# A change to a kernel

A Trainium2 kernel in raw Bass. Each change is traced through the code before it is run; then its result is given, and at the end why.

## The inputs

From the reference program:

~~~python
D_MODEL = 1024
BATCH = 1
SEQ = 512
DEPTH = 2
DEC_BATCH = 8
DEC_SEQ = 4
PAST_LEN = 256
PAGE_SIZE = 128
N_A_LAYERS = DEPTH // 2
N_B_LAYERS = DEPTH - N_A_LAYERS
RET_HEADS = 6
RET_DK = 128
RET_DV = 128
RET_W = RET_HEADS * RET_DV
RET_CHUNK = 128
ROPE_BASE = 10000.0
FOX_HEADS = 12
FOX_HD = 64
FOX_W = FOX_HEADS * FOX_HD
FOX_QBLOCK = 128
FORGET_BIAS = 3.0
MEM_LEN = 256
MEM_HEADS = 4
MEM_HD = 64
MEM_W = MEM_HEADS * MEM_HD
MIX_W = RET_W + MEM_W
IN_A_W = 4 * RET_W + MEM_W
IN_B_W = FOX_W + MEM_W
KV_SHARED_W = 2 * FOX_W + FOX_HEADS
N_GROUPS = 4
EXPERTS_PER_GROUP = 8
TOP_K_IN_GROUP = 2
D_EXPERT = 256
DEEPNORM_ALPHA = (2 * DEPTH) ** 0.25
DEEPNORM_BETA = (8 * DEPTH) ** -0.25
LN_EPS = 1e-5
HEAD_NORM_EPS = 1e-6
kernel_name = 'yoco_retention_fox_hmoe_step'
F32 = jnp.float32
~~~

The reference program's inputs, by name, type and shape:

~~~text
x_prompt: float32 [1, 512, 1024]
x_sample: float32 [8, 4, 1024]
mem_prompt: float32 [1, 256, 1024]
state_ret: float32 [1, 8, 6, 128, 128]
cache_fox_k: float32 [20, 128, 12, 64]
cache_fox_v: float32 [20, 128, 12, 64]
cache_fox_logf: float32 [20, 128, 12]
cache_mem_k: float32 [2, 8, 256, 4, 64]
cache_mem_v: float32 [2, 8, 256, 4, 64]
page_table: int32 [8, 2]
w_in_a: float32 [1, 1024, 3328]
w_in_b: float32 [1, 1024, 1024]
w_kv_shared: float32 [1024, 1548]
b_forget: float32 [12]
w_o: float32 [2, 1024, 1024]
w_mem_kv: float32 [2, 1024, 512]
ln1_g: float32 [2, 1024]
ln1_b: float32 [2, 1024]
ln2_g: float32 [2, 1024]
ln2_b: float32 [2, 1024]
w_group: float32 [2, 1024, 4]
b_group: float32 [2, 4]
w_route: float32 [2, 4, 1024, 8]
b_route: float32 [2, 4, 8]
w_up: float32 [2, 4, 8, 1024, 512]
w_down: float32 [2, 4, 8, 256, 1024]
~~~

## The kernel

This version passes the check below. Parts that the changes do not touch are left out, as marked.

~~~python
from contextlib import ExitStack
import numpy as np
import concourse.bass as bass
from concourse import mybir
F32 = mybir.dt.float32
F32R = mybir.dt.float32r
I32 = mybir.dt.int32
U32 = mybir.dt.uint32
ALU = mybir.AluOpType
ACT = mybir.ActivationFunctionType
AX = mybir.AxisListType
P = 128
D = 1024
KD = D // P
SEQ, DB, DS = 512, 8, 4
NS = DB * DS
NT = SEQ // P + 1
ST = NT - 1
ROWS = [P] * ST + [NS]
TOK = SEQ + NS
LAYERS = 2
RH, RD = 6, 128
RW = RH * RD
FH, FD = 12, 64
FW = FH * FD
MH, MD, ML = 4, 64, 256
MW = MH * MD
PG, PAGE = 2, 128
NG, EG = 4, 8
NE = NG * EG
# ... lines 31 to 33 left out
SLOTS = 64
XB = (4, 2, 4, 2)
PAIRS = NE // 2
MORE = 16
FAR = 4096
STEPS = [SLOTS + P * k for k in range(4)]
NEG = -1.0e30
CONST = {}
# ... lines 42 to 50 stand in the diff
    f = np.float32
    c = np.zeros((P, CW), f)
    def put(name, a):
        lo, hi = CONST[name]
        a = np.asarray(a, f)
        c[:a.shape[0], lo:hi] = a.reshape(a.shape[0], hi - lo)
# ... lines 57 to 59 left out
    def power(h, n):
        return np.exp((lg[h] * np.asarray(n, f)).astype(f)).astype(f)
# ... lines 62 to 65 left out
    put("iota", np.tile(i, (P, 1)))
    diff = i[None, :] - i[:, None]
    put("decay", np.stack([np.where(diff >= 0, power(h, np.maximum(diff, 0)), 0) for h in range(RH)], 1))
    put("qdecay", np.stack([np.tile(power(h, i + 1), (P, 1)) for h in range(RH)], 1))
    put("kdecay", np.stack([power(h, P - 1 - i) for h in range(RH)], 1))
    same = (t[:, None] // DS) == (t[None, :] // DS)
# ... lines 72 to 81 stand in the diff
    b = np.zeros((P, 60), f)
    b[:, 28:32] = 1
    put("batch_s", b)
    valid = i[:, None] < np.array(ROWS)[None, :]
    token = i[:, None] + P * np.arange(NT)[None, :]
    put("token", np.tile((token - FAR) * valid, (1, 2)))
# ... lines 88 to 90 left out
    put("turn", np.tile(np.where(e % 2, 1, -1), (P, 1)))
    put("first", np.tile(np.where(e % 2, SLOTS, SLOTS - 1), (P, 1)))
    r = i % 32
    put("mem_head", np.tile((r[:, None] // DS == np.arange(MH)[None, :]) & (r[:, None] < MH * DS), (1, 2)))
    put("steps", np.tile(np.array(STEPS), (P, 1)))
    pos = np.concatenate([np.arange(SEQ), PG * PAGE + t % DS]).astype(f)
    half = RD // 2
# ... lines 98 to 104 left out
def build(nc, x_prompt, x_sample, mem_prompt, state_ret, cache_fox_k, cache_fox_v, cache_fox_logf, cache_mem_k,
# ... lines 106 to 111 left out
    def S(name):
        if name not in sems:
            sems[name] = ctx.enter_context(nc.semaphore(name))
        return sems[name]
    with ctx:
        where = {}
# ... lines 118 to 123 left out
        x_rows_t, x_cols_t, mix_t = sb("x_rows", NT * D), sb("x_cols", KD * TOK), sb("mix_cols", KD * TOK)
        const_t = sb("const", CW)
        big = sb("expert_weights", 4 * 3072)
        ring = sb("weight_ring", 3 * 3072)
        work = sb("work", 2 * NT * RW)
        mem_kv_t, mem_kt_t = sb("mem_kv", 2 * 2 * 512), sb("mem_kt", 2 * 2 * ML)
# ... lines 130 to 137 left out
        ps = ctx.enter_context(nc.psum_tensor("ps", [P, 8 * 512], F32))
# ... lines 139 to 141 left out
        def view(t, at, *shape, rows=(0, P)):
            n = int(np.prod(shape))
            v = t[rows[0]:rows[1], at:at + n]
            if len(shape) == 2:
                v = v.rearrange("p (a b) -> p a b", a=shape[0])
            elif len(shape) == 3:
                v = v.rearrange("p (a b c) -> p a b c", a=shape[0], b=shape[1])
            return v
        def C(name, rows=P):
            lo, hi = CONST[name]
            return const_t[0:rows, lo:hi]
        def bank(b, lo=0, hi=512, rows=(0, P)):
            return ps[rows[0]:rows[1], b * 512 + lo:b * 512 + hi]
# ... lines 155 to 158 left out
        ident = C("ident")
        memkv = view(mem_kv_t, 0, 2, 2, 512)
        memkt = view(mem_kt_t, 0, 2, 2, ML)
        qT = view(big, 0, 6, TOK)
        kT = view(big, 6 * TOK, 6, TOK)
        V = view(big, 12 * TOK, NT, RW)
        free0 = 12 * TOK + NT * RW
        state_p = view(big, free0, RH, P)
# ... lines 167 to 177 stand in the diff
        rope_v = view(work, 0, 4, TOK)
        mem_rows = view(work, NT * RW, 2, D)
# ... lines 180 to 186 stand in the diff
            at[0] += int(np.prod(shape))
            assert at[0] <= 900
            return v
        stats, mv, rstd = sm(NT, 12), sm(NT, 2), sm(NT)
        hstats, hmv, hrs = sm(RH, 6), sm(NT * RH, 2), sm(NT * RH)
# ... lines 192 to 199 left out
        eps_ln, eps_hn = sm(1), sm(1)
# ... lines 201 to 242 left out
        wo_v = view(ring, 0, KD, D)
        wo_r, wo_lo = view(big_r, 0, KD, D), view(ring_r, 0, KD, D)
        mix_r = [view(big_r, KD * D + KD * P * k, KD, P) for k in range(2)]
        MX_lo = view(mix_lo, 0, KD, TOK)
# ... lines 247 to 252 stand in the diff
        hid = view(work, 3 * D + 256, DE)
        hid_cols = view(work, 4 * D, 2, P)
# ... lines 255 to 258 left out
        yg = [view(work, 0, 2, D), view(big, 0, 2, D)]
        yg1 = [view(big, 2 * D * i, 2, D) for i in range(NT)]
# ... lines 261 to 270 left out
        first, s10, b10, p10 = [view(work, 365 + 10 * k, 10) for k in range(4)]
# ... lines 272 to 275 left out
        sums = [view(work, 1284 + 48 * k, 48) for k in range(2)]
# ... lines 277 to 281 left out
        earlier = view(work, 1880, 2, NE)
# ... lines 283 to 289 left out
        before = view(work, 7136, MORE, NE)
# ... lines 291 to 310 left out
        PC_AT = [(6 * P, 10 * P), (2 * P, 6 * P), (0, 2 * P)]
# ... lines 312 to 335 left out
        def _(sp):
            def mem_weights(n):
                sp.dma_start(mem_w0[n], cols(w_mem_kv[0], MW * n, MW * n + MW)).then_inc(S(f"mkv_w{n}"), 16)
            lo, hi = CONST["ident"]
            sp.dma_start(const_t[:, lo:hi], consts[:, lo:hi]).then_inc(S("mem_in"), 16)
# ... lines 341 to 345 left out
            def ln_params(p):
                if p:
                    sp.wait_ge(S("x_ready"), NT * p)
                g, b = ((ln1_g, ln1_b), (ln2_g, ln2_b))[p % 2]
                sp.dma_start(ln_t[:, 0:D], g[p // 2:p // 2 + 1, :].partition_broadcast(P)).then_inc(S("ln_in"), 16)
                sp.dma_start(ln_t[:, D:2 * D], b[p // 2:p // 2 + 1, :].partition_broadcast(P)).then_inc(S("ln_in"), 16)
            def output_weights(l):
                sp.wait_ge(S("fm_mm"), 2 if l == 0 else 10)
                if l:
                    sp.wait_ge(S("tok_done"), 2)
                for half in range(2):
                    sp.dma_start(wo_v[:, :, 512 * half:512 * half + 512], cols(w_o[l], 512 * half, 512 * half + 512)) \
                        .then_inc(S("wo_in"), 16)
                s = S("route_in")
                sp.dma_start(wr[:, :, 0:NG], w_group[l].rearrange("(k p) g -> p k g", p=P)).then_inc(s, 16)
# ... lines 361 to 363 left out
                sp.dma_start(biasr[:, 0:NG], b_group[l:l + 1, :].partition_broadcast(P)).then_inc(s, 16)
                sp.dma_start(biasr[:, NG:], b_route[l:l + 1].rearrange("a g e -> a (g e)").partition_broadcast(P)) \
# ... lines 366 to 372 stand in the diff
                    sp.dma_start(mkc[:, b], cache_mem_k[l, b].rearrange("(t p) h d -> p t (h d)", p=P)) \
                        .then_inc(S("mk_in"), 16)
            def mem_values(l):
                sp.wait_ge(S("tok_done"), l + 1)
# ... lines 377 to 392 stand in the diff
                for b in range(2):
                    down_weights(l, b, b)
                sp.wait_ge(S("rt_mm"), NT * (l + 1))
# ... lines 396 to 403 stand in the diff
                        sp.wait_ge(S("down_done"), r * 2 + (PAIRS * l + q - 1))
                        for b in (2 * q, 2 * q + 1):
                            down_weights(l, r * 4 + b, b)
# ... lines 407 to 419 left out
                sp.wait_ge(S("down_done"), PAIRS * (l + 1))
            def expert_rows(l, i):
                if i == 0:
                    sp.wait_ge(S("y_out"), 16 * PAIRS * (l + 1))
                    sp.wait_ge(S("rows_done"), l + 1)
# ... lines 425 to 431 stand in the diff
                sp.dma_start(fnb[:, h % 2, :], minus_sums[h:h + 1, :].partition_broadcast(P)) \
# ... lines 433 to 439 left out
            sp.dma_start(view(work, 0, 4 * TOK), rope).then_inc(S("rope_in"), 16)
            chunk(1)
            mem_weights(1)
            sp.dma_start(const_t[:, hi:], consts[:, hi:]).then_inc(S("tables"), 16)
            sp.dma_start(bf_b, b_forget.rearrange("(a h) -> a h", a=1).partition_broadcast(P)).then_inc(S("tables"), 16)
            sp.dma_start(pages[0:1, :], page_table.rearrange("b g -> (b g)").rearrange("(a n) -> a n", a=1)) \
                .then_inc(S("tables"), 16)
            for m in range(2, CH_S):
                chunk(m)
# ... lines 449 to 458 stand in the diff
            experts(0)
# ... lines 460 to 472 left out
            sp.wait_ge(S("tables"), 48)
# ... lines 474 to 506 left out
        def _(pool):
# ... lines 508 to 548 left out
            def mem_outputs(l):
                pool.wait_ge(S("mkv_ev"), (4, 7)[l])
# ... lines 551 to 563 stand in the diff
            for n in range(DB * PG):
                pg = pool.value_load(pages[0:1, n:n + 1], min_val=0, max_val=cache_fox_k.shape[0] - 1)
# ... lines 566 to 572 left out
            pool.dma_start(fox_v_p[0].rearrange("(t p) h d -> p t (h d)", p=P), V[:, 0:ST]).then_inc(S("kv_out"), 16)
            pool.dma_start(fox_v_s.rearrange("b t h d -> (b t) (h d)"), V[0:NS, ST]).then_inc(S("kv_out"), 16)
            pool.wait_ge(S("f_step"), 5)
            pool.dma_start(fox_f_p[0].rearrange("(t p) h -> p t h", p=P), logf[:, 0:ST]).then_inc(S("small_out"), 16)
            pool.dma_start(fox_f_s.rearrange("b t h -> (b t) h"), logf[0:NS, ST]).then_inc(S("small_out"), 16)
# ... lines 578 to 582 left out
            for h in range(FH):
                f = slice(64 * (h % 2), 64 * (h % 2) + 64)
                nc.gpsimd.tensor_copy(qbd[f, h // 2, :, DS * h:DS * h + DS],
                                      qT[f, h // 2, SEQ:TOK].rearrange("p (b t) -> p b t", b=DB)).then_inc(S("qbd"), 1)
# ... lines 587 to 589 left out
            nc.gpsimd.tensor_tensor(cq_rows[0:NS, :, 0:QR].rearrange("p b (h t) -> p b h t", t=DS),
                                    by_row(cq[0:NS, ST, :].unsqueeze(1).unsqueeze(3), NS, DB, FH, DS),
                                    by_row(token, NS, DB, FH, DS), ALU.mult).then_inc(S("qbd"), 1)
            nc.gpsimd.tensor_copy(own_row[0:NS].rearrange("p b (h t) -> p b h t", t=DS),
                                  by_row(token, NS, DB, FH, DS)).then_inc(S("qbd"), 1)
            nc.gpsimd.tensor_copy(negc_rows[0:NS].rearrange("p (h t) -> p h t", t=DS),
                                  by_row(negc[0:NS, ST, :].unsqueeze(2), NS, FH, DS)).then_inc(S("qbd"), 1)
            pool.wait_ge(S("qbd"), FH + 3)
            nc.gpsimd.tensor_copy(negp_rows.rearrange("p g b (h t) -> p (g b h) t", t=DS),
                                  by_row(negp.rearrange("p g c -> p (g c)").unsqueeze(2), P, PG * DB * FH, DS)) \
                .then_inc(S("qbd"), 1)
            dispatch(1)
            pool.wait_ge(S("x_out"), 16 * NT)
# ... lines 603 to 610 stand in the diff
            def keep_clock(b, n):
                lo = CONST["decay"][0]
                for _ in range(n):
                    mm(bank(b), ident, const_t[:, lo:lo + 512], start=True, stop=True)
# ... lines 615 to 646 left out
            def mem_logits(l, i):
                n0 = ST * l
                if n0 + i >= 2:
                    pe.wait_ge(S("mp_e"), n0 + i - 1)
                for h in range(MH):
                    f = slice(64 * (h % 2), 64 * (h % 2) + 64)
                    o = ML * (h // 2)
                    last = mm(bank(2 * (i % 2) + h % 2, o, o + ML), mqT[f, h // 2, P * i:P * i + P],
                              memkt[f, l, h // 2, :], start=True, stop=True)
                last.then_inc(S("mp_l"), 1)
            def mem_prompt_attention(l):
                n0 = ST * l
                def turn(i):
# ... lines 660 to 766 left out
            def project_and_route(l):
# ... lines 768 to 792 left out
                mm(ranks[:, 4:5], C("ones"), cnt[:, 3:4], start=False, stop=True).then_inc(S("rank_mm"), 1)
# ... lines 794 to 802 left out
            def turn_rows():
                for half in range(2):
                    for k in range(4):
# ... lines 806 to 821 stand in the diff
                    pe.wait_ge(S("xg_in"), r * 32 + (16 * (s + q) + 32))
                    turn_rows().then_inc(S("xg_free"), 1)
                pe.wait_ge(S("hid"), r * 2 + (s + q + 1))
                for f in range(2):
                    last = tr(bank(1, P * f, P * f + P), hid_f[:, :, f], ident)
                last.then_inc(S("hid_tr"), 1)
# ... lines 828 to 841 stand in the diff
                s = l * PAIRS
                if l == 0:
                    pe.sem_inc(S("xg_free"), 1)
# ... lines 845 to 855 stand in the diff
                pe.wait_ge(S("places"), 4 * l + 4)
# ... lines 857 to 946 left out
            def front(n):
                for j in range(2):
# ... lines 949 to 954 left out
                    last.then_inc(S("rsc"), 1)
                for j in range(2):
                    if n:
                        pe.wait_ge(S("rkd"), 2 * (n - 1) + j + 1)
# ... lines 959 to 961 left out
                    last.then_inc(S("rkt"), 1)
            def back(n):
                for j in range(2):
                    u = 2 * n + j
                    pe.wait_ge(S("rsm"), u + 1)
                    if n:
                        pe.wait_ge(S("rcp"), u - 1)
                        pe.wait_ge(S("rst"), u - 1)
                    for h in range(3 * j, 3 * j + 3):
# ... lines 971 to 976 stand in the diff
                    for h in range(3 * j, 3 * j + 3):
                        o = P * (h % 3)
                        last = mm(bank(6 + j, o, o + P), kd[n % 2][:, h, :], V[:, n, P * h:P * h + P], start=True,
# ... lines 980 to 1034 stand in the diff
                    o = 2048 + 1024 * (i % 2) + n * h
                    last = tr(ps[:, o:o + n], R[0:n, i, P * h:P * h + P], ident[0:n, 0:n])
# ... lines 1037 to 1209 left out
            def own_logits(p):
# ... lines 1211 to 1220 left out
                for r in range(2):
                    mm(o[r], own_row[0:NS, 2 * p + r, :], C("causal_s", NS), start=False, stop=True,
                       skip_group_check=True)
            def page_logits(p, g):
# ... lines 1225 to 1228 left out
                for h in range(6):
                    for r in range(2):
                        mm(o[r], qbd[:, h, 2 * p + r, :], fkT[(m + r) % 4][:, h, :], start=False, stop=False,
                           skip_group_check=True)
# ... lines 1233 to 1259 left out
            for q in range(GR):
# ... lines 1261 to 1263 left out
                for c0, c1, bk in ((0, 512, 4 + 2 * (q % 2)), (512, FW, 5 + 2 * (q % 2))):
                    mm(bank(bk, 0, c1 - c0), fs_p[0:NS, q, PG, :], V[0:NS, ST, c0:c1], start=True, stop=False,
                       skip_group_check=True)
                    for b in (2 * q, 2 * q + 1):
                        r0 = 64 * (b % 2)
                        for g in range(PG):
                            last = mm(bank(bk, 0, c1 - c0, rows=(r0, r0 + QR)), fs_p[:, q, g, r0:r0 + QR],
                                      fvc[PG * b + g][:, c0:c1], start=False, stop=(g == PG - 1),
                                      skip_group_check=True)
# ... lines 1273 to 1281 left out
            mem_prompt_attention(1)
            mem_sample_attention(1)
# ... lines 1284 to 1294 stand in the diff
                        pe.wait_ge(S("yg_ev"), 2 * (i - 2) + half + 1)
                    for j in range(2):
                        last = mm(bank(b, rows=(0, n)), ident[0:n, 0:n], yg1[i][0:n, j, 512 * half:512 * half + 512],
# ... lines 1298 to 1300 left out
        def _(act):
# ... lines 1302 to 1426 left out
            def experts(l):
# ... lines 1428 to 1449 left out
                with act.If(more > 0):
                    with act.Fori(0, more) as x:
# ... lines 1452 to 1457 left out
                        for half in range(2):
                            last = af(yb[:, 512 * half:512 * half + 512], bank(4 + half), ACT.Copy,
                                      scale=wslot[:, bass.ds(x + PAIRS, 1)])
# ... lines 1461 to 1498 left out
            def queries(n, dst, scale):
                act.wait_ge(S("fm_mm"), n + 1)
                o = 1024 * (n % 2) + FM0
                af(dst, ps[:, o:o + TOK], ACT.Copy, scale=scale).then_inc(S("fm_ev"), 1)
# ... lines 1503 to 1505 left out
            def decayed_keys(n):
                for j in range(2):
                    act.wait_ge(S("rkt"), 2 * n + j + 1)
                    if n >= 2:
                        act.wait_ge(S("rkv"), 2 * (n - 2) + j + 1)
                    for h in range(3 * j, 3 * j + 3):
                        o = P * (h % 3)
                        last = af(kd[n % 2][:, h, :], bank(2 + j, o, o + P), ACT.Copy, scale=C("kdecay")[:, h:h + 1])
                    last.then_inc(S("rkd"), 1)
# ... lines 1515 to 1544 stand in the diff
                    .then_inc(S("tk_cp"), 1)
# ... lines 1546 to 1666 left out
        def _(dve):
            v = nc.vector
            count = [0]
            def link(ins):
                count[0] += 1
                ins.then_inc(S("dve_c"), 1)
                dve.wait_ge(S("dve_c"), count[0])
            def bc(ap, shape):
                return ap.broadcast_to(shape)
# ... lines 1676 to 1819 left out
                v.tensor_tensor(ohs4[:, :, t], oh4[:, :, t], by_choice(C("turn"), n, NE), ALU.mult)
                v.tensor_tensor(th4[:, :, t], oh4[:, :, t], by_choice(C("first"), n, NE), ALU.mult)
# ... lines 1822 to 1934 left out
            def combine():
                for i in range(NT):
                    n = ROWS[i]
                    dve.wait_ge(S(f"yg_in{i % 2}"), 16 * (i // 2 + 1))
                    link(v.scalar_tensor_tensor(X[0:n, i], X[0:n, i], ALPHA, yg[i % 2][0:n, 0], ALU.mult, ALU.add))
                    v.tensor_tensor(X[0:n, i], X[0:n, i], yg[i % 2][0:n, 1], ALU.add).then_inc(S("yg_used"), 1)
# ... lines 1941 to 1948 left out
            def last_norms():
# ... lines 1950 to 1956 stand in the diff
                            y = yg1[i][0:n, :, 512 * half:512 * half + 512]
# ... lines 1958 to 1988 left out
            for h in range(2 * RH):
# ... lines 1990 to 1996 left out
                ins.then_inc(S("rope_ev"), 1)
                dve.wait_ge(S("rope_ev"), h + 1)
# ... lines 1999 to 2002 left out
            lg = np.log(np.float32(1) - np.float32(2) ** (np.float32(-5) - np.arange(RH, dtype=np.float32)))
            g_chunk = [float(x) for x in np.exp(lg.astype(np.float32) * np.float32(P))]
            g_step = [float(x) for x in np.exp(lg.astype(np.float32) * np.float32(DS))]
# ... lines 2006 to 2014 stand in the diff
                                    C("decay")[:, 384 * j:384 * j + 384], ALU.mult).then_inc(S("rsm"), 1)
            def norm_and_gate(n, rows, heads, count):
                dve.wait_ge(S("rcp"), count)
                for h in heads:
                    last = v.bn_stats(hstats[0:rows, h, :], R[0:rows, n, P * h:P * h + P])
                link(last)
                for h in heads:
                    last = v.bn_aggr(hmv[0:rows, RH * n + h, :], hstats[0:rows, h, :])
                link(last)
                for h in heads:
                    r = R[0:rows, n, P * h:P * h + P]
                    last = v.scalar_tensor_tensor(r, r, hmv[0:rows, RH * n + h, 0:1], G[0:rows, n, P * h:P * h + P],
                                                  ALU.subtract, ALU.mult)
                return last
            def state_update(n):
                for j in range(2):
                    dve.wait_ge(S("rkv"), 2 * n + j + 1)
                    if n == 0:
                        v.tensor_copy(state_p[:, 3 * j:3 * j + 3].rearrange("p h e -> p (h e)"),
                                      bank(6 + j, 0, 384)).then_inc(S("rst"), 1)
                        continue
                    for h in range(3 * j, 3 * j + 3):
# ... lines 2037 to 2083 stand in the diff
            attention_to_routes(0)
            experts(0)
# ... lines 2086 to 2126 left out
                link(v.tensor_tensor(fdiag[h % 2], fdiag[h % 2], bc(C("causal").unsqueeze(1), [P, ST, P]), ALU.add))
# ... lines 2128 to 2195 left out
~~~

## The check

Each version is built for the chip and then run in the instruction-level simulator with its race detector on. The run must end, and the outputs must be finite and agree with the reference within bounds. A version can fail by a data race, a semaphore race, a deadlock, NaN or inf, wrong values, a read of memory that it has not written, or a refusal by the build. The simulator fills memory that was never written with NaN and refuses most reads of bytes that still belong to an earlier tile.

## Change 1, to the kernel above

~~~diff
--- before.py
+++ after.py
@@ -42,9 +42,9 @@
 CW = 0
 for _name, _w in (("ident", P), ("tri", P), ("strict", P), ("ones", P), ("iota", P),
                   ("decay", RH * P), ("qdecay", RH * P), ("kdecay", RH), ("decay_s", RH * NS), ("qdecay_s", RH * NS),
-                  ("kdecay_s", RH * DB), ("causal", P), ("causal_s", NS), ("tri_s", NS), ("batch_s", 60),
+                  ("kdecay_s", 2 * RH), ("causal", P), ("causal_s", NS), ("tri_s", NS), ("batch_s", 60),
                   ("token", 2 * NT), ("target", 2 * NT), ("valid", NT), ("steps", 4), ("mem_head", 2 * MH), ("block_s", DB * NS),
-                  ("fox_head", FH), ("turn", NE), ("first", NE)):
+                  ("fox_head", FH), ("turn", NE), ("first", NE), ("stack", NS)):
     CONST[_name] = (CW, CW + _w)
     CW += _w
 def shape_constants():
@@ -72,10 +72,11 @@
     ds = t[None, :] - t[:, None]
     put("decay_s", np.stack([np.where(same & (ds >= 0), power(h, np.maximum(ds, 0)), 0) for h in range(RH)], 1))
     put("qdecay_s", np.stack([np.tile(power(h, t % DS + 1), (P, 1)) for h in range(RH)], 1))
-    put("kdecay_s", np.stack([np.where((t[:, None] // DS) == np.arange(DB)[None, :],
-                                       power(h, DS - 1 - t % DS)[:, None], 0) for h in range(RH)], 1))
+    put("kdecay_s", np.stack([np.where(((i % NS)[:, None] // DS) == 2 * (i // NS)[:, None] + np.arange(2)[None, :],
+                                       power(h, DS - 1 - (i % NS) % DS)[:, None], 0) for h in range(RH)], 1))
     put("causal", np.where(i[None, :] <= i[:, None], 0, NEG))
     put("causal_s", np.where(same & (ds <= 0), 0, NEG))
+    put("stack", (i % NS)[:, None] == t[None, :])
     put("tri_s", same & (ds >= 0))
     put("fox_head", (i % 64)[:, None] // DS == np.arange(FH)[None, :])
     put("block_s", np.tile(((t[None, :] // DS) == np.arange(DB)[:, None])[None], (P, 1, 1)))
@@ -167,11 +168,14 @@
         scm = [view(x_cols_t, 0, RH, P), view(big, free0 + RW, RH, P)]
         kd = [view(x_cols_t, RW, RH, P), view(x_cols_t, 3 * RW, RH, P)]
         qd = [view(x_cols_t, 2 * RW, RH, P), view(x_cols_t, 4 * RW, RH, P)]
-        kds = view(big, free0 + 2 * RW, 2, P)
-        qds = view(big, free0 + 2 * RW + 256, 2, NS)
-        scs = view(big, free0 + 2 * RW + 320, 2, NS)
-        vbd = [view(x_cols_t, 0, DB * P), view(x_cols_t, DB * P, DB * P)]
-        qbs = view(x_cols_t, 5 * RW, 2, DB, NS)
+        qds = view(big, free0 + 2 * RW, RH, NS)
+        scs = view(big, free0 + 2 * RW + RH * NS, RH, NS)
+        kds = view(ring, 0, RH, P)
+        v_four = view(ring, RW, RH, P)
+        qbs = ring[:, 2 * RW:4 * RW].rearrange("p (h b t) -> p h b t", h=RH, b=DB)
+        vbd = view(ring, 4096, RH, 2, P)
+        o_four = view(ring, 4096 + 2 * RW, 2, P)
+        scores_s = view(ring, 4096 + 2 * RW + 2 * P, RH, NS)
         assert free0 + 1920 <= 4 * 3072
         R = view(work, 0, NT, RW)
         G = view(work, NT * RW, NT, RW)
@@ -180,7 +184,8 @@
         ropeA = view(work, 4 * TOK, TOK)
         ropeB = view(work, 5 * TOK, TOK)
         memT = view(big, 12 * TOK, KD, ML)
-        st_s = view(mix_t, 0, 3, DB * P)
+        st_s = [view(ring, 6144 + DB * P * h, DB * P) for h in range(3)] + [view(ring, 3072, DB * P)] \
+            + [view(x_cols_t, DB * P * h, DB * P) for h in range(2)]
         at = [0]
         def sm(*shape):
             v = view(small, at[0], *shape)
@@ -247,6 +252,7 @@
         wr = view(ring, KD * D, KD, NG + NE)
         WU = [view(big, 0, KD, 512), view(big, 4096, KD, 512), view(ring, 0, KD, 512), view(ring, 4096, KD, 512)]
         WD = [view(big, 8192, 2, D), view(big, 8192 + 2048, 2, D), view(mix_t, 0, 2, D), view(mix_t, 2048, 2, D)]
+        WU_NEXT, WD_NEXT = view(x_cols_t, 0, KD, 512), view(mem_kv_t, 0, 2, D)
         xg, yb = view(work, 4832, D), view(work, D, D)
         xgT = view(work, 2 * D, KD, P)
         sg = view(work, 3 * D, DE)
@@ -366,7 +372,7 @@
                     .then_inc(s, 16)
             def mem_keys(l):
                 if l == 0:
-                    sp.wait_ge(S("rkv"), 2 * ST + RH)
+                    sp.wait_ge(S("st_out"), 16 * RH)
                 else:
                     sp.wait_ge(S("tok_done"), 2)
                 for b in range(DB):
@@ -377,16 +383,44 @@
                 for b in range(DB):
                     sp.dma_start(mvc[:, b], cache_mem_v[l, b].rearrange("(t p) h d -> p t (h d)", p=P)) \
                         .then_inc(S("mv_in"), 16)
-            def up_weights(l, pair, q):
+            def up_weights(l, pair, q, which=(0, 1)):
                 for half in range(2):
                     k = slice(4 * half, 4 * half + 4)
-                    for b in (2 * q, 2 * q + 1):
+                    for b in [2 * q + j for j in which]:
                         sp.dma_start(WU[b][:, k], w_up[l].rearrange("g e (p k) f -> p (g e) k f", p=P)
                                      [:, bass.ds(pair * 2 + b % 2, 1), k].rearrange("p a k f -> p (a k) f")) \
                             .then_inc(S((f"up_half{q}", f"up_in{q}")[half]), 16)
             def down_weights(l, e, b):
                 sp.dma_start(WD[b], w_down[l].rearrange("g e (p k) f -> p (g e) k f", p=P)[:, bass.ds(e, 1)]
                              .rearrange("p a k f -> p (a k) f")).then_inc(S(f"down_in{b // 2}"), 16)
+            def third_pair(to_up, to_down, j):
+                sp.dma_start(to_up, w_up[1].rearrange("g e (p k) f -> p (g e) k f", p=P)[:, 4 + j]).then_inc(S("third_in"), 16)
+                if j:
+                    up_weights(1, 4, 0, (0,))
+                    sp.wait_ge(S("down_done"), PAIRS + 1)
+                sp.dma_start(to_down, w_down[1].rearrange("g e (p k) f -> p (g e) k f", p=P)[:, 4 + j]) \
+                    .then_inc(S("third_in"), 16)
+            def next_experts_of_layer_1():
+                sp.wait_ge(S("small_out"), 96)
+                third_pair(WU_NEXT, WD_NEXT, 0)
+                ln_params(3)
+                sp.wait_ge(S("up_done"), PAIRS + 1)
+                third_pair(WU[1], WD[1], 1)
+                down_weights(1, 8, 0)
+                sp.wait_ge(S("up_done"), PAIRS + 2)
+                up_weights(1, 3, 1)
+                sp.wait_ge(S("down_done"), PAIRS + 2)
+                for b in (2, 3):
+                    down_weights(1, 4 + b, b)
+                sp.wait_ge(S("up_done"), PAIRS + 3)
+                up_weights(1, 4, 0, (1,))
+                sp.wait_ge(S("down_done"), PAIRS + 3)
+                down_weights(1, 9, 1)
+                sp.wait_ge(S("up_done"), PAIRS + 4)
+                up_weights(1, 5, 1)
+                sp.wait_ge(S("down_done"), PAIRS + 4)
+                for b in (2, 3):
+                    down_weights(1, 8 + b, b)
             def experts(l):
                 sp.wait_ge(S("wo_mm"), 10 * (l + 1))
                 up_weights(l, 0, 0)
@@ -396,8 +430,11 @@
                 up_weights(l, 1, 1)
                 for b in range(2, 4):
                     down_weights(l, b, b)
-                ln_params(2 * l + 1)
-                with sp.Fori(1, NE // 4) as r:
+                if l == 0:
+                    ln_params(1)
+                else:
+                    next_experts_of_layer_1()
+                with sp.Fori(1 if l == 0 else 3, NE // 4) as r:
                     for q in range(2):
                         sp.wait_ge(S("up_done"), r * 2 + (PAIRS * l + q - 1))
                         up_weights(l, r * 2 + q, q)
@@ -425,7 +462,7 @@
                 if l == 0 and i >= 2:
                     sp.wait_ge(S("yg_used"), i - 1)
                 n = ROWS[i]
-                to, landed = (yg[i % 2], f"yg_in{i % 2}") if l == 0 else (yg1[i], f"yl_in{i}")
+                to, landed = (yg[i % 2], f"yg_in{i % 2}") if l == 0 else (yg1[i], f"yg_in{i}")
                 sp.dma_start(to[0:n], ys.rearrange("(j t) d -> t j d", j=2)[P * i:P * i + n]).then_inc(S(landed), 16)
             def sums_of_head(h):
                 sp.wait_ge(S("fp_s"), 3 * (h - 1))
@@ -449,10 +486,10 @@
             ln_params(0)
             sp.wait_ge(S("fm_mm"), 2)
             for h in range(RH):
-                if h >= 3:
-                    sp.wait_ge(S(f"st_out{h % 3}"), 16 * (h // 3))
-                sp.dma_start(st_s[:, h % 3].rearrange("p (b e) -> p b e", b=DB),
-                             state_ret[0, :, h].rearrange("b d e -> d b e")).then_inc(S(f"st_in{h % 3}"), 16)
+                if h == 4:
+                    sp.wait_ge(S("rkv"), 6)
+                sp.dma_start(st_s[h].rearrange("p (b e) -> p b e", b=DB),
+                             state_ret[0, :, h].rearrange("b d e -> d b e")).then_inc(S(f"st_in{h // 2}"), 16)
             mem_keys(0)
             output_weights(0)
             mem_values(0)
@@ -551,13 +588,37 @@
                 for out, lo in ((mem_k_p, 0), (mem_v_p, MW)):
                     pool.dma_start(out[l, 0].rearrange("(t p) h d -> p t (h d)", p=P), memkv[:, l, :, lo:lo + MW]) \
                         .then_inc(S("small_out"), 16)
+            def decayed_queries(n):
+                nc.gpsimd.tensor_tensor(qd[n % 2], qT[:, :, P * n:P * n + P],
+                                        C("qdecay").rearrange("p (h t) -> p h t", h=RH), ALU.mult).then_inc(S("pool_q"), 1)
+            def spread(a, *shape):
+                return a.broadcast_to(list(shape))
             mem_outputs(0)
+            pool.wait_ge(S("tables"), 48)
+            pool.wait_ge(S("rope_ev"), 12)
+            pool.wait_ge(S("rsc"), 1)
+            decayed_queries(1)
+            nc.gpsimd.tensor_tensor(qds, qT[:, :, SEQ:TOK], C("qdecay_s").rearrange("p (h t) -> p h t", h=RH), ALU.mult) \
+                .then_inc(S("pool_q"), 1)
+            pool.wait_ge(S("s_pre"), 2)
+            pool.wait_ge(S("pool_q"), 2)
+            nc.gpsimd.tensor_tensor(qbs, spread(qds.unsqueeze(2), P, RH, DB, NS),
+                                    spread(C("block_s").rearrange("p (b t) -> p b t", b=DB).unsqueeze(1), P, RH, DB, NS),
+                                    ALU.mult).then_inc(S("pool_q"), 1)
+            decayed_queries(2)
+            nc.gpsimd.tensor_tensor(scs[0:NS], scores_s[0:NS], C("decay_s", NS).rearrange("p (h t) -> p h t", h=RH), ALU.mult) \
+                .then_inc(S("pool_q"), 1)
+            nc.gpsimd.tensor_tensor(vbd, spread(v_four.unsqueeze(2), P, RH, 2, P),
+                                    spread(C("kdecay_s").rearrange("p (h q) -> p h q", h=RH).unsqueeze(3), P, RH, 2, P),
+                                    ALU.mult).then_inc(S("pool_q"), 1)
+            pool.wait_ge(S("rr"), 4)
+            decayed_queries(3)
             pool.wait_ge(S("rst"), 2 * ST)
             pool.dma_start(ret_prompt[0, 0].rearrange("h d e -> d h e"), state_p).then_inc(S("rs_out"), 16)
             for h in range(RH):
                 pool.wait_ge(S("rst"), 2 * ST + h + 1)
                 pool.dma_start(ret_sample[0, :, h].rearrange("b d e -> d b e"),
-                               st_s[:, h % 3].rearrange("p (b e) -> p b e", b=DB)).then_inc(S(f"st_out{h % 3}"), 16)
+                               st_s[h].rearrange("p (b e) -> p b e", b=DB)).then_inc(S("st_out"), 16)
             dispatch(0)
             mem_outputs(1)
             pool.wait_ge(S("tables"), 48)
@@ -603,8 +664,7 @@
             pool.wait_ge(S("kv_out"), 64)
             pool.wait_ge(S("small_out"), 96)
             pool.wait_ge(S("rs_out"), 16)
-            for k in range(3):
-                pool.wait_ge(S(f"st_out{k}"), 32)
+            pool.wait_ge(S("st_out"), 16 * RH)
         @block.tensor
         def _(pe):
             mm, tr = nc.tensor.matmul, nc.tensor.transpose
@@ -806,16 +866,22 @@
                         kk = 4 * half + k
                         last = tr(bank(2 + half, P * k, P * k + P), xg_k[:, :, kk], ident)
                 return last
-            def pair(l, r, q, last_pair):
+            def pair(l, r, q, last_pair, third=False, fewer=0):
                 s = l * PAIRS
+                up, down = [WU[2 * q], WU[2 * q + 1]], [WD[2 * q], WD[2 * q + 1]]
+                if third:
+                    up[0], down[0] = WU_NEXT, WD_NEXT
                 pe.wait_ge(S("xgt"), r * 2 + (s + q + 1))
-                pe.wait_ge(S(f"up_half{q}"), r * 32 + (16 * s + 32))
+                if third:
+                    pe.wait_ge(S("third_in"), 64)
+                else:
+                    pe.wait_ge(S(f"up_half{q}"), r * 32 + (16 * s + 32 - fewer))
                 for k in range(KD):
-                    if k == KD // 2:
-                        pe.wait_ge(S(f"up_in{q}"), r * 32 + (16 * s + 32))
+                    if k == KD // 2 and not third:
+                        pe.wait_ge(S(f"up_in{q}"), r * 32 + (16 * s + 32 - fewer))
                     for j in range(2):
                         t = slice(SLOTS * j, SLOTS * j + SLOTS)
-                        last = mm(bank(0, rows=(t.start, t.stop)), xgT[:, k, t], WU[2 * q + j][:, k, :],
+                        last = mm(bank(0, rows=(t.start, t.stop)), xgT[:, k, t], up[j][:, k, :],
                                   start=(k == 0), stop=(k == KD - 1))
                 last.then_inc(S("up_done"), 1)
                 if not last_pair:
@@ -828,14 +894,15 @@
                 pe.wait_ge(S("y_ev"), r * 2 + (s + q + 1))
                 if last_pair:
                     keep_clock(2, 3)
-                pe.wait_ge(S(f"down_in{q}"), r * 32 + (16 * s + 32))
+                if not third:
+                    pe.wait_ge(S(f"down_in{q}"), r * 32 + (16 * s + 32 - fewer))
                 pe.wait_ge(S("hid_cp"), r * 2 + (s + q + 1))
                 for half in range(2):
                     for f in range(2):
                         for j in range(2):
                             t = slice(SLOTS * j, SLOTS * j + SLOTS)
                             last = mm(bank(4 + half, rows=(t.start, t.stop)), hid_cols[:, f, t],
-                                      WD[2 * q + j][:, f, 512 * half:512 * half + 512], start=(f == 0),
+                                      down[j][:, f, 512 * half:512 * half + 512], start=(f == 0),
                                       stop=(f == 1))
                 last.then_inc(S("down_done"), 1)
             def experts(l):
@@ -845,11 +912,19 @@
                 pe.wait_ge(S("slots"), 3 * l + 1)
                 pe.wait_ge(S("xg_in"), 16 * (s + 1))
                 turn_rows().then_inc(S("xg_free"), 1)
-                with pe.Fori(0, PAIRS // 2 - 1) as r:
-                    for q in range(2):
-                        pair(l, r, q, False)
+                if l == 0:
+                    with pe.Fori(0, PAIRS // 2 - 1) as r:
+                        for q in range(2):
+                            pair(l, r, q, False)
+                else:
+                    for r in range(2):
+                        for q in range(2):
+                            pair(l, r, q, False, third=(r, q) == (1, 0))
+                    with pe.Fori(2, PAIRS // 2 - 1) as r:
+                        for q in range(2):
+                            pair(l, r, q, False, fewer=(32, 0)[q])
                 for q in range(2):
-                    pair(l, PAIRS // 2 - 1, q, q == 1)
+                    pair(l, PAIRS // 2 - 1, q, q == 1, fewer=(32, 0)[q] if l else 0)
                 more = pe.value_load(lists[0:1, 16:17], min_val=0, max_val=MORE)
                 pe.wait_ge(S("xgt"), s + PAIRS)
                 pe.wait_ge(S("y_ev"), s + PAIRS + 1)
@@ -971,6 +1046,7 @@
                         o = bank(4 + j, P * (h % 3), P * (h % 3) + P)
                         last = mm(o, scm[n % 2][:, h, :], V[:, n, P * h:P * h + P], start=True, stop=(n == 0))
                         if n:
+                            pe.wait_ge(S("pool_q"), (1, 4, 7)[n - 1])
                             last = mm(o, qd[n % 2][:, h, :], state_p[:, h, :], start=False, stop=True)
                     last.then_inc(S("rr"), 1)
                     pe.wait_ge(S("rkd"), u + 1)
@@ -980,55 +1056,74 @@
                                   stop=True)
                     last.then_inc(S("rkv"), 1)
             pe.wait_ge(S("fm_ev"), 2)
+            def rows_before_samples():
+                for h in range(RH):
+                    mm(bank(4, NS * h, NS * h + NS, rows=(0, NS)), kT[:, h, SEQ:TOK], qT[:, h, SEQ:TOK], start=True, stop=True)
+                    o = (2048 + RH * NS + P * h) if h < 2 else (2560 + P * (h - 2))
+                    for j in range(4):
+                        mm(ps[NS * j:NS * j + NS, o:o + P], kT[:, h, SEQ:TOK], ident, start=True, stop=True,
+                           skip_group_check=True)
+                for lo, hi in ((0, 512), (512, RW)):
+                    for j in range(4):
+                        last = mm(ps[NS * j:NS * j + NS, 3072 + lo:3072 + hi], ident[0:NS, 0:NS], V[0:NS, ST, lo:hi],
+                                  start=True, stop=True, skip_group_check=True)
+                last.then_inc(S("s_pre"), 1)
             front(0)
             pe.wait_ge(S("tm_ev"), 20)
+            rows_before_samples()
+            pe.wait_ge(S("s_pre"), 2)
             for n in range(1, ST):
                 front(n)
                 back(n - 1)
-            def sample_front(h):
+            def sample_out(h):
+                b = h % 2
                 if h >= 2:
-                    pe.wait_ge(S("rsm"), 2 * ST + h - 1)
-                    pe.wait_ge(S("rkd"), 2 * ST + h - 1)
-                mm(bank(h % 2, 0, NS, rows=(0, NS)), kT[:, h, SEQ:TOK], qT[:, h, SEQ:TOK], start=True,
-                   stop=True).then_inc(S("rsc"), 1)
-                tr(bank(2 + h % 2, 0, P, rows=(0, NS)), kT[:, h, SEQ:TOK], ident).then_inc(S("rkt"), 1)
-            def sample_back(h):
-                b = h % 2
-                pe.wait_ge(S("rsm"), 2 * ST + h + 1)
+                    pe.wait_ge(S("ro_cp"), h - 1)
+                mm(bank(b, 0, P, rows=(0, NS)), scs[0:NS, h, :], V[0:NS, ST, P * h:P * h + P], start=True, stop=False,
+                   skip_group_check=True)
+                pe.wait_ge(S(f"st_in{h // 2}"), 32)
+                for r in range(2):
+                    for j in range(4):
+                        q = 2 * j + r
+                        last = mm(bank(b, 0, P, rows=(NS * j, NS * j + NS)), qbs[:, h, q, :], st_s[h][:, P * q:P * q + P],
+                                  start=(r == 0 and j > 0), stop=(r == 1), skip_group_check=True)
+                last.then_inc(S("ro"), 1)
+            def sample_out_sum(h):
+                pe.wait_ge(S("ro_cp"), h + 1)
                 if h >= 2:
                     pe.wait_ge(S("rcp"), 2 * ST + h - 1)
-                o = bank(4 + b, 0, P, rows=(0, NS))
-                mm(o, scs[0:NS, b, :], V[0:NS, ST, P * h:P * h + P], start=True, stop=False)
-                pe.wait_ge(S(f"st_in{h % 3}"), 16 * (h // 3 + 1))
-                for q in range(DB):
-                    last = mm(o, qbs[:, b, q, :], st_s[:, h % 3, P * q:P * q + P], start=False, stop=(q == DB - 1))
-                last.then_inc(S("rr"), 1)
-                pe.wait_ge(S("rkd"), 2 * ST + h + 1)
-                pe.wait_ge(S("rst"), 2 * ST + h)
-                for q in range(2):
-                    last = mm(bank(6 + q), kds[0:NS, b, :], vbd[b][0:NS, 512 * q:512 * q + 512], start=True,
-                              stop=True)
+                mm(bank(2 + h % 2, 0, P, rows=(0, NS)), C("stack"), o_four[:, h % 2, :], start=True, stop=True) \
+                    .then_inc(S("rr"), 1)
+            def sample_state(h):
+                b = 4 + 2 * (h % 2)
+                if h >= 2:
+                    pe.wait_ge(S("rst"), 2 * ST + h - 1)
+                for j in (0, 2, 1, 3):
+                    rows = slice(NS * j, NS * j + NS)
+                    last = mm(bank(b + j // 2, 256 * (j % 2), 256 * (j % 2) + 256), kds[rows, h, :],
+                              vbd[rows, h].rearrange("p q e -> p (q e)"), start=True, stop=True, skip_group_check=True)
                 last.then_inc(S("rkv"), 1)
+            back(ST - 1)
             pe.wait_ge(S("rsm"), 2 * ST)
             pe.wait_ge(S("rkd"), 2 * ST)
-            sample_front(0)
-            sample_front(1)
-            back(ST - 1)
             pe.wait_ge(S("rcp"), 2 * ST)
+            pe.wait_ge(S("rst"), 2 * ST)
             for h in range(RH):
-                if 2 <= h + 1 < RH:
-                    sample_front(h + 1)
-                sample_back(h)
-            pe.wait_ge(S("rsm"), 2 * ST + RH)
-            pe.wait_ge(S("rkd"), 2 * ST + RH)
+                sample_out(h)
+                sample_state(h)
+                if h:
+                    sample_out_sum(h - 1)
+            sample_out_sum(RH - 1)
             mem_logits(0, 0)
-            mem_logits(0, 1)
             pe.wait_ge(S("rst"), 2 * ST + RH)
-            pe.wait_ge(S("rcp"), 2 * ST + RH)
-            keep_clock(7, 2)
             for i in range(NT):
                 n = ROWS[i]
-                pe.wait_ge(S("gated"), i + 1)
+                if i == ST:
+                    pe.wait_ge(S("rcp"), 2 * ST + RH)
+                    mem_logits(0, 1)
+                    pe.wait_ge(S("head_sd"), 6)
+                else:
+                    pe.wait_ge(S("gated"), i + 1)
                 if i >= 2:
                     pe.wait_ge(S("tk_cp"), i - 1)
                 for h in range(RH):
@@ -1284,11 +1379,11 @@
             project_and_route(1)
             experts(1)
             for i in range(2):
-                pe.wait_ge(S(f"yl_in{i}"), 16)
+                pe.wait_ge(S(f"yg_in{i}"), 16)
                 keep_clock(7, 3)
             for i in range(2, NT):
                 n = ROWS[i]
-                pe.wait_ge(S(f"yl_in{i}"), 16)
+                pe.wait_ge(S(f"yg_in{i}"), 16)
                 for half in range(2):
                     b = 2 * (i % 2) + half
                     if i >= 4:
@@ -1515,30 +1610,44 @@
             act.wait_ge(S("rope_ev"), 12)
             act.wait_ge(S("tables"), 48)
             decayed_keys(0)
+            act.wait_ge(S("s_pre"), 1)
+            af(scores_s[0:NS], bank(4, 0, RH * NS, rows=(0, NS)).rearrange("p (h t) -> p h t", h=RH), ACT.Copy)
+            af(kds[:, 0:2], bank(4, RH * NS, RH * NS + 2 * P).rearrange("p (h d) -> p h d", h=2), ACT.Copy)
+            af(kds[:, 2:RH], bank(5).rearrange("p (h d) -> p h d", h=4), ACT.Copy)
+            af(v_four, ps[:, 3072:3072 + RW].rearrange("p (h d) -> p h d", h=RH), ACT.Copy).then_inc(S("s_pre"), 1)
             for n in range(ST):
                 if n + 1 < ST:
                     decayed_keys(n + 1)
                 for j in range(2):
                     act.wait_ge(S("rr"), 2 * n + j + 1)
                     af(R[:, n, 384 * j:384 * j + 384], bank(4 + j, 0, 384), ACT.Copy).then_inc(S("rcp"), 1)
-            def sample_keys(h):
-                act.wait_ge(S("rkt"), 2 * ST + h + 1)
-                if h >= 2:
-                    act.wait_ge(S("rkv"), 2 * ST + h - 1)
-                af(kds[0:NS, h % 2, :], bank(2 + h % 2, 0, P, rows=(0, NS)), ACT.Copy).then_inc(S("rkd"), 1)
-            sample_keys(0)
+            def sample_row_out(h):
+                act.wait_ge(S("rr"), 2 * ST + h + 1)
+                af(R[0:NS, ST, P * h:P * h + P], bank(2 + h % 2, 0, P, rows=(0, NS)), ACT.Copy) \
+                    .then_inc(S("rcp"), 1)
+            def gate_heads(lo, hi):
+                for u in range(lo, hi):
+                    i, h = u // RH, u % RH
+                    r = R[:, i, P * h:P * h + P]
+                    last = af(r, r, ACT.Copy, scale=hrs[:, u:u + 1])
+                    if h == RH - 1:
+                        last.then_inc(S("gated"), 1)
             for h in range(RH):
-                if h + 1 < RH:
-                    sample_keys(h + 1)
-                act.wait_ge(S("rr"), 2 * ST + h + 1)
-                af(R[0:NS, ST, P * h:P * h + P], bank(4 + h % 2, 0, P, rows=(0, NS)), ACT.Copy) \
-                    .then_inc(S("rcp"), 1)
-            act.wait_ge(S("head_sd"), 1)
-            af(hrs, hmv[:, :, 1], ACT.Sqrt, bias=eps_hn[:, 0:1]).then_inc(S("head_sd"), 1)
-            for k in range(3):
-                act.wait_ge(S(f"st_out{k}"), 32)
+                act.wait_ge(S("ro"), h + 1)
+                af(o_four[:, h % 2, :], bank(h % 2, 0, P), ACT.Copy).then_inc(S("ro_cp"), 1)
+                if h == 0:
+                    act.wait_ge(S("head_sd"), 1)
+                    af(hrs[:, 0:ST * RH], hmv[:, 0:ST * RH, 1], ACT.Sqrt, bias=eps_hn[:, 0:1]).then_inc(S("head_sd"), 1)
+                    act.wait_ge(S("head_sd"), 3)
+                if h:
+                    sample_row_out(h - 1)
+                gate_heads(4 * h, 4 * h + 4)
+            sample_row_out(RH - 1)
             for i in range(NT):
                 n = ROWS[i]
+                if i == ST:
+                    act.wait_ge(S("head_sd"), 4)
+                    af(hrs[:, ST * RH:], hmv[:, ST * RH:, 1], ACT.Sqrt, bias=eps_hn[:, 0:1]).then_inc(S("head_sd"), 1)
                 act.wait_ge(S("tk_mm"), i + 1)
                 o = 2048 + 1024 * (i % 2)
                 af(MX[:, 0:6, P * i:P * i + n], ps[:, o:o + 6 * n].rearrange("p (h n) -> p h n", h=6), ACT.Copy) \
@@ -1950,7 +2059,7 @@
                 def add_rows(i):
                     n = ROWS[i]
                     if i < 2:
-                        dve.wait_ge(S(f"yl_in{i}"), 16)
+                        dve.wait_ge(S(f"yg_in{i}"), 16 * (4 - i))
                     for half in range(2):
                         xc = X[0:n, i, 512 * half:512 * half + 512]
                         if i < 2:
@@ -2006,9 +2115,6 @@
             def decayed(n):
                 if n >= 2:
                     dve.wait_ge(S("rr"), 2 * (n - 1))
-                if n:
-                    v.tensor_tensor(qd[n % 2], qT[:, :, P * n:P * n + P],
-                                    C("qdecay").rearrange("p (h t) -> p h t", h=RH), ALU.mult)
                 for j in range(2):
                     dve.wait_ge(S("rsc"), 2 * n + j + 1)
                     v.tensor_tensor(scm[n % 2][:, 3 * j:3 * j + 3].rearrange("p h t -> p (h t)"), bank(j, 0, 384),
@@ -2037,47 +2143,31 @@
                         last = v.scalar_tensor_tensor(state_p[:, h, :], state_p[:, h, :], g_chunk[h],
                                                       bank(6 + j, P * (h % 3), P * (h % 3) + P), ALU.mult, ALU.add)
                     last.then_inc(S("rst"), 1)
-            def sample_parts(h):
-                b = h % 2
-                if h >= 2:
-                    dve.wait_ge(S("rr"), 2 * ST + h - 1)
-                link(v.tensor_tensor(qds[:, b, :], qT[:, h, SEQ:TOK], C("qdecay_s")[:, NS * h:NS * h + NS], ALU.mult))
-                v.tensor_tensor(qbs[:, b], bc(qds[:, b, :].unsqueeze(1), [P, DB, NS]),
-                                C("block_s").rearrange("p (b t) -> p b t", b=DB), ALU.mult)
-                dve.wait_ge(S("rsc"), 2 * ST + h + 1)
-                v.tensor_tensor(scs[0:NS, b, :], bank(b, 0, NS, rows=(0, NS)),
-                                C("decay_s", NS)[:, NS * h:NS * h + NS], ALU.mult)
-                if h >= 2:
-                    dve.wait_ge(S("rkv"), 2 * ST + h - 1)
-                v.tensor_tensor(vbd[b][0:NS].rearrange("p (b e) -> p b e", b=DB),
-                                bc(V[0:NS, ST, P * h:P * h + P].unsqueeze(1), [NS, DB, P]),
-                                bc(C("kdecay_s", NS)[:, DB * h:DB * h + DB].unsqueeze(2), [NS, DB, P]), ALU.mult) \
-                    .then_inc(S("rsm"), 1)
             dve.wait_ge(S("tables"), 48)
             decayed(0)
             for n in range(ST):
                 if n + 1 < ST:
                     decayed(n + 1)
+                state_update(n)
+                last = norm_and_gate(n, P, range(RH), 2 * n + 2)
+                if n + 1 < ST:
+                    link(last)
                 else:
-                    sample_parts(0)
-                    sample_parts(1)
-                state_update(n)
-                link(norm_and_gate(n, P, range(RH), 2 * n + 2))
+                    last.then_inc(S("head_sd"), 1)
             for h in range(RH):
-                if 2 <= h + 1 < RH:
-                    sample_parts(h + 1)
+                b = 2048 + 1024 * (h % 2)
                 dve.wait_ge(S("rkv"), 2 * ST + h + 1)
-                v.scalar_tensor_tensor(st_s[:, h % 3, :], st_s[:, h % 3, :], g_step[h], ps[:, 3072:4096], ALU.mult,
-                                       ALU.add).then_inc(S("rst"), 1)
+                v.scalar_tensor_tensor(st_s[h], st_s[h], g_step[h], ps[:, b:b + 1024], ALU.mult, ALU.add) \
+                    .then_inc(S("rst"), 1)
+                if h == 0:
+                    dve.wait_ge(S("head_sd"), 2)
+                    v.reciprocal(hrs[:, 0:ST * RH], hrs[:, 0:ST * RH]).then_inc(S("head_sd"), 1)
             norm_and_gate(ST, NS, range(RH), 2 * ST + RH).then_inc(S("head_sd"), 1)
-            dve.wait_ge(S("head_sd"), 2)
-            link(v.reciprocal(hrs, hrs))
-            for i in range(NT):
-                n = ROWS[i]
-                r = R[0:n, i].rearrange("p (h e) -> p h e", h=RH)
-                v.tensor_tensor(r, r, bc(hrs[0:n, RH * i:RH * i + RH].unsqueeze(2), [n, RH, P]), ALU.mult) \
-                    .then_inc(S("gated"), 1)
             mem_queries(0)
+            dve.wait_ge(S("head_sd"), 5)
+            link(v.reciprocal(hrs[:, ST * RH:], hrs[:, ST * RH:]))
+            r = R[0:NS, ST].rearrange("p (h e) -> p h e", h=RH)
+            v.tensor_tensor(r, r, bc(hrs[0:NS, ST * RH:].unsqueeze(2), [NS, RH, P]), ALU.mult).then_inc(S("head_sd"), 1)
             mem_prompt(0)
             weights_remainder(0, 5, KD)
             mem_sample(0)
~~~

### Trace

**Step 1. Hunks in order.**
- Constants: `kdecay_s` becomes 2 wide per head, and `stack` (NS wide) is added.
- Views: `kds`, `v_four`, `qbs`, `vbd`, `o_four`, `scores_s` move into `ring`. `st_s` becomes six buffers in `ring` and `x_cols_t`. `qds`, `scs` grow in `big`.
- `WU_NEXT` lies in `x_cols_t`, `WD_NEXT` in `mem_kv_t`.
- SP: `mem_keys(0)` waits `st_out` instead of `rkv`. A hand-unrolled layer-1 expert prefetch uses `third_in`; `yl_in` becomes `yg_in`; the `st_in` loads change.
- Pool: `decayed_queries`, `qds`, `qbs`, `scs`, `vbd`, all on `pool_q`; a single `st_out`.
- PE: `pair(third, fewer)`, `rows_before_samples`, `sample_out`, `sample_out_sum`, `sample_state`.
- ACT: sample copies, `o_four` copies, `gate_heads`.
- DVE: sample parts removed, `head_sd` extended to 6.

**Step 2. Ring layout in columns.** `kds` is 0–768, `v_four` 768–1536, `qbs` 1536–3072, `st_s[3]` 3072–4096, `vbd` 4096–5632, `o_four` 5632–5888, `scores_s` 5888–6080, `st_s[0..2]` 6144–9216. The ring has 9216 columns, so it fits with no overlap. In `big`, 1536 + 192 + 192 = 1920 matches the assert.

**Step 3. `rows_before_samples`.** Bank 4 holds scores in columns 0–192 and two heads' keys in 192–448. Bank 5 holds four heads, and banks 6 and 7 hold V. Are later `start=True` writes into bank 4 harmful? They clear bits, not data, as the Trainium skill's PSUM page states, and nothing here accumulates. PE raises `s_pre` to 1, ACT's last copy raises it to 2, and `pe.wait_ge(S("s_pre"), 2)` precedes `front(1)` and `back(0)`. This is ordered.

**Step 4. `pool_q`.** The increments are decayed(1)=1, qds=2, qbs=3, decayed(2)=4, scs=5, vbd=6, decayed(3)=7. `back(n)` waits (1,4,7) for n=1,2,3. `back(3)` now runs before every `sample_out`, so `scs`, `qbs`, `vbd` are complete. Query 3 reuses `qd[1]` after `rr` 4, which is the end of `back(1)`'s reads of `qd[1]`. The qds-to-qbs hop on Pool is held by `pool_q` 2.

**Step 5. State math.** Row quadrant j and half r stand for batch 2j+r. `kdecay_s` tests `(i%32)//4 == 2*(i//32)+r`, which agrees. `sample_state` writes column 256j across two banks, and DVE reads 1024 columns from 2048 + 1024*(h%2), so the layouts match. In `sample_out`, quadrant 0 is started by the `scs` product, quadrants 1–3 by r=0, and r=1 accumulates. `stack` sums the four quadrants. The values are right.

**Step 6. Row tiles in `sample_state`.** The j=0 and j=1 products come from different 32-row tiles and write the same bank, with j=2 between them. The skill's PSUM page says different row tiles may not access one bank at once and that software must order them. Only issue order stands here. This is a possible bank conflict, but whether the simulator sees an overlap cannot be settled from the lines.

**Step 7. State loads.** h=4 waits `rkv` 6, so `back(2)`, the last even step, has finished with `scm[0]`, `kd[0]`, `qd[0]` before `st_s[4]` and `st_s[5]` overwrite x_cols 0–2048. Each `st_in{k}` takes two DMAs, and PE waits 32, the full count. Loads 0–3 wait only `fm_mm` 2; the last projection's order is in left-out lines.

**Step 8. `head_sd` chain.** DVE norm 3 gives 1, ACT sqrt 2, DVE reciprocal in h=0 3, the sample norm 4, ACT sqrt 5, DVE 6. At h=0 ACT waits 3, while DVE needs `rkv` 2ST+1, which PE gives after `sample_out(0)` and `sample_state(0)`, and `head_sd` 2, which ACT gives before it waits. PE's `sample_out_sum(2)` needs `rcp` 2ST+1, which ACT gives at its h=1 turn. There is no cycle.

**Step 9. `o_four` reuse between heads.** ACT's copy for head h waits `ro` h+1. `sample_out(h)` stands after `sample_out_sum(h-2)` on PE, whose matmuls complete in program order. Reuse among heads is closed.

**Step 10. Who next writes the ring?** `output_weights(0)` loads `wo_v = view(ring, 0, KD, D)`, columns 0–8192. `o_four` 5632–5888 is row k=5 (5120–6144), columns 512–768, inside the half=1 DMA. SP's waits before it are `sp.wait_ge(S("st_out"), 16 * RH)` in `mem_keys(0)` and `fm_mm` 2, already met. The calls `mem_keys(0)` and `output_weights(0)` are adjacent, and the printed bodies hold no other wait on this path.

**Step 11. Does `st_out` 96 imply that `o_four` is finished?** Going backwards: the head-5 store waits `rst` 2ST+6, from DVE's update, which waits `rkv` 2ST+6, from the last matmul of `sample_state(5)`. PE's order there is `sample_out(5)`, `sample_state(5)`, `sample_out_sum(4)`, and after the loop `sample_out_sum(RH - 1)`. Both sums read `o_four` after the matmul that raised `rkv`. ACT's copy for head 5 into `o_four[1]` (5760–5888) waits only `ro` 6 and stands behind 20 gate operations.

DVE's earlier wait `head_sd` 2 reaches back only to ACT's h=0 sqrt. `ro_cp`, `rr` and `rcp` of heads 4 and 5 feed PE, ACT and DVE's final `norm_and_gate`, none of which lies on the path to `st_out`. So the SP DMA into columns 5632–5888 is ordered after neither ACT's write of `o_four[1]` nor PE's reads for heads 4 and 5. The DMA's own latency and the preceding key loads separate them in time, but no semaphore does.

**Step 12. The other ring buffers at that DMA.** `kds`, `vbd`, `qbs` are read no later than `sample_state(5)`, and `st_s` is covered by `st_out`. Only `o_four` escapes the wait.

**Step 13. Expert prefetch.** `third_in` gets four DMAs, 64 in all. The pair in the third place skips 32 on `up_half0`, `up_in0`, `down_in0`, and `fewer=32` applies to q=0 from r=2, consistent with base 256. WU[1] is refilled after `up_done` 9 + 8, that is PAIRS+1; WD[1] after `down_done` PAIRS+1. `small_out` 96 covers six stores before `mem_kv_t` is overwritten. These counts close.

**Step 14. `yg_in` reuse.** `yg_in0` reaches 48 in layer 0 and 64 in layer 1; `yg_in1` reaches 32 and 48. `16 * (4 - i)` gives 64 and 48. PE's wait for 16 is met early but guards only `keep_clock`, which reads constants.

**Step 15. Weighing.** The arithmetic, counts and liveness hold up. The unguarded place is `o_four`, against the output-weight load released by `st_out`. It is missing on every schedule as an ordering; the row-tile overlap of step 6 is a lesser candidate of the same kind. The forecast is a data race report on the ring.

Verdict before the run: it fails with a data race (chance of passing: 24 in 100).

### Result

The version failed with a data race.

~~~text
PsumBankConflict: PSUM bank conflict (core 0): PE WRITE(ps) and the earlier PE WRITE(ps) both use PSUM bank 4, partitions 0-31, and nothing orders them: the earlier instruction is PE instruction #1406 and engine PE is only synchronized with PE instructions through #1396. PSUM collision: two Tensor Engine matmuls from different row tiles (stationary operands at SBUF partitions 0 and 32, tiling mode 32x128) write the same PSUM bank quadrant (partitions 0-127 and 0-127) without ordering. The PE array runs different row tiles of one tiling mode concurrently; on trn2 this is NRT error 1004 (PSUM_COLLISION) at 4 or more fp32 columns per matmul and silently wrong sums at 1-2 columns.
Prior Instruction I-3295 :  PE Matmult out=[dt.float32@ps_set+2048:[[4096, 128], [1, 256]]] in=[dt.float32@weight_ring_set+4096:[[9216, 32], [1, 256]], dt.float32@weight_ring_set:[[9216, 32], [1, 128]]] start_tensor_calc=True stop_tensor_calc=True tile_size=(32, 128) tile_position=(0, 0) 
Current Instruction I-3297 :  PE Matmult out=[dt.float32@ps_set+2304:[[4096, 128], [1, 256]]] in=[dt.float32@weight_ring_set+299008:[[9216, 32], [1, 256]], dt.float32@weight_ring_set+294912:[[9216, 32], [1, 128]]] start_tensor_calc=True stop_tensor_calc=True tile_size=(32, 128) tile_position=(32, 0) 
~~~

## Trying a fix

Step 6 found it: `sample_state(0)` writes j=0 from row tile 0 (#1406) and j=1 from row tile 32 into bank 4, with PE synchronized only through #1396. A completion wait must separate both same-bank pairs. Step 11's `o_four` gap needs a wait too.

~~~diff
--- before.py
+++ after.py
@@ -360,4 +360,6 @@
                 if l:
                     sp.wait_ge(S("tok_done"), 2)
+                else:
+                    sp.wait_ge(S("rr"), 2 * ST + RH)
                 for half in range(2):
                     sp.dma_start(wo_v[:, :, 512 * half:512 * half + 512], cols(w_o[l], 512 * half, 512 * half + 512)) \
@@ -1100,4 +1102,7 @@
                     pe.wait_ge(S("rst"), 2 * ST + h - 1)
                 for j in (0, 2, 1, 3):
+                    if j == 1:
+                        last.then_inc(S("s_pre"), 1)
+                        pe.wait_ge(S("s_pre"), h + 3)
                     rows = slice(NS * j, NS * j + NS)
                     last = mm(bank(b + j // 2, 256 * (j % 2), 256 * (j % 2) + 256), kds[rows, h, :],
~~~

`s_pre` stands at 2 before the first head, so j=2 raises it to h + 3, after j=0 has completed, and both banks are ordered before j=1 and j=3. PE has already waited for 2, so the added increments follow those that Pool and ACT count. SP waits `rr` 14, after every `o_four` access, and feeds nothing that leads there. No new semaphore is needed. A hidden fault in left-out lines is the main risk, and a pass is likely. Chance of passing: 77 in 100.

The patched version passed the check.

The pass confirms that the `s_pre` increment on j=2 and the wait for h + 3 cure the bank conflict; the version was not run on a chip. They give up the overlap of j=0 and j=2 with j=1 and j=3. The `rr` wait closes the gap of step 11 on the code, but no run tested it alone. "must separate" is too strong: a separate bank for each row tile would also do.

## Why change 1 failed

The rule is in the Trainium skill's PSUM page: different row tiles may not access one PSUM bank at the same time, and software has to order them. Before the change every state product took its operands from `kds[0:NS, b, :]` and `vbd[b][0:NS, ...]`, one row tile, and wrote its own `bank(6 + q)`. A chip would be at risk too: that page measured error 1004 at four or more fp32 columns, and each product here has 256.

The trace in hindsight. The verdict was right, but mainly for another cause: step 15 rests on `o_four`, while the reported pair is the one step 6 named.

Step 6 is false in "cannot be settled from the lines": the loop prints no wait between j=0 and j=1, and the page it cites forbids exactly that. Step 15 is false in "a lesser candidate", since it is the conflict reported. The forecast of a report on the ring is false as well: the report names a PSUM bank.

Steps 10 to 12 stand on the code: `st_out` at 96 leaves uses of `o_four` by heads 4 and 5 unordered with the `wo_v` load. The first run stopped before it could show this. Step 7 leaves an order to left-out lines.

To carry over. When a change splits matmuls into row tiles by slicing operands at partitions 32j, list the PSUM bank and quadrants each tile writes; two row tiles of one tiling mode that share a bank and quadrant need a cure such as a wait on the first one's completion, an explicit drain or separate banks, and issuing another matmul of that mode in between orders nothing.
